# Two-layer modulated backbone: attention, Fourier mixing, gated convolution and MLPs

A Trainium2 kernel in raw Bass, and a series of changes to it. Each change is traced through the code, then its result is given.

The sync engine streams weight slabs of four chunks into `raw` and modulation slabs into `mraw`, while the scalar engine makes a high part and the vector engine a low part of each weight slab. The tensor engine multiplies both parts group by group into PSUM, and the scalar and vector engines add the two halves of each result and apply rotary embedding, softmax, squared ReLU, convolution and normalization. Between weight slabs the vector engine also accumulates modulation units of 16 slabs into `acc`. Most orderings are explicit: an instruction, or the last of a run of them, increments a counting semaphore, and readers and rewriters wait for a count. Most loops over groups are `Fori` loops whose waited counts are computed from the loop index.

## The inputs

The reference program's inputs, by name, type and shape:

~~~text
x: float32 [1, 256, 2048]
c: float32 [1, 2048]
ctx: float32 [1, 256, 2048]
c_ctx: float32 [2048]
w_mod: float32 [2, 2048, 12288]
b_mod: float32 [2, 12288]
norm_gains: float32 [2, 4, 2048]
att_w_in: float32 [1, 2048, 2560]
att_sink: float32 [1, 8]
att_w_out: float32 [1, 2048, 2048]
conv_w_in: float32 [1, 2048, 6144]
conv_w: float32 [1, 3, 2048]
conv_w_out: float32 [1, 2048, 2048]
mlp_w1: float32 [2, 2048, 8192]
mlp_w2: float32 [2, 8192, 2048]
~~~

## The kernel

This version passes the check below. Parts that the changes do not touch are left out, as marked.

~~~python
from contextlib import ExitStack
import concourse.bass as bass
from concourse import mybir
F32 = mybir.dt.float32
F32R = mybir.dt.float32r
ALU = mybir.AluOpType
ACT = mybir.ActivationFunctionType
AX_X = mybir.AxisListType.X
RADD = bass.bass_isa.ReduceOp.add
P = 128
D = 2048
T = 256
KC = D // P
GW = 256
SLOTS = 4
CPS = KC // SLOTS
HEADS, KV_HEADS, HD = 8, 2, 128
GQA = HEADS // KV_HEADS
FOURIER = D // 2
FG = 4
D_FF = 4 * D
QUARTERS = D_FF // D
SCALE = float(HD) ** -0.5
EPS_COL, SEL_COL, TAB_W = 2050, 2048, 2052
HALF = D // 2
UNIT = KC
W_START = 0
START_GROUPS = 16
PG_K, PG_V, PG_Q, PG_F = 0, 2, 4, 8
PG_WO = 12
PG_MLP = (20, 116)
PG_CONV = 84
PG_CO = 108
W_K, W_V = 64, 68
def slab_of(pg):
    return 4 * pg + 56
UNITS = [(0, 2, 0), (0, 2, 1), (0, 4, 0), (0, 4, 1), (0, 3, 0), (0, 3, 1), (0, 5, 0), (0, 5, 1),
# ... lines 38 to 40 left out
def unit_col(u):
    l, v, h = UNITS[u]
    return l * 6 * KC + v * KC + h * (KC // 2)
def backbone_program(nc, x_in, c_in, ctx_in, c_ctx, w_mod, b_mod, gains, att_w_in, sink, att_w_out,
                     conv_w_in, conv_w, conv_w_out, mlp_w1, mlp_w2, tables, out):
    with ExitStack() as ctx:
        def sb(name, shape, dt=F32):
            return ctx.enter_context(nc.sbuf_tensor(name, shape, dt))
        def sem(name):
            return ctx.enter_context(nc.semaphore(name))
# ... lines 51 to 76 left out
        ps = ctx.enter_context(nc.psum_tensor("ps", [P, 8, 512], F32))
# ... lines 78 to 129 left out
        def _(sp):
            def rows(t):
                return t.rearrange("(c p) -> c p", p=P)
            stage = acc[:, 0, :]
            sp.dma_start(tab[:, :], tables).then_inc(tab_landed, 16)
            sp.dma_start(stage[0:16, 0:128], rows(c_in.rearrange("a d -> (a d)"))).then_inc(small_landed, 16)
            sp.dma_start(stage[16:32, 0:128], rows(c_ctx)).then_inc(small_landed, 16)
            sp.dma_start(stage[:, 128:256], gains.rearrange("l g (c p) -> (l g c) p", p=P)).then_inc(small_landed, 16)
            for l in range(2):
                sp.dma_start(stage[0:96, 256 + 128 * l:384 + 128 * l],
                             b_mod[l].rearrange("(c p) -> c p", p=P)).then_inc(small_landed, 16)
            sp.dma_start(stage[0:48, 512:640], conv_w.rearrange("a k (c p) -> (a k c) p", p=P)).then_inc(small_landed, 16)
            sp.dma_start(sinkr[:, :], sink).then_inc(small_landed, 16)
            sp.dma_start(fq[:, :, :].rearrange("p c t -> p (c t)").rearrange("p (a d) -> p a d", a=2),
                         x_in[0].rearrange("(a p) d -> p a d", p=P)).then_inc(x_landed, 16)
            sp.dma_start(y[:, :, :].rearrange("p c t -> p (c t)").rearrange("p (a d) -> p a d", a=2),
                         ctx_in[0].rearrange("(a p) d -> p a d", p=P)).then_inc(ctx_landed, 16)
            def load_slab(w, s, src):
                if not (isinstance(w, int) and w < SLOTS):
                    sp.wait_ge(lo_ready, w - (SLOTS - 1))
                sp.dma_start(raw[:, s, :].rearrange("p (c n) -> p c n", c=CPS), src).then_inc(w_landed[s], 16)
            def w_slab(wt, row0, col0, s):
                return wt[bass.ds(row0 + s * CPS * P, CPS * P), bass.ds(col0, GW)].rearrange("(c p) n -> p c n", p=P)
            def load_unit_slab(m, slot, l, k, col0):
                if not (isinstance(m, int) and m < 2):
                    sp.wait_ge(m_used, m - 1)
                sp.dma_start(mraw[:, slot, :], w_mod[l, bass.ds(k * P, P), bass.ds(col0, HALF)]).then_inc(m_landed[slot], 16)
            def group_and_units(w0, wt, row0, col0, m0, k0, l, mcol, n_m):
                for s in range(SLOTS):
                    if wt is not None:
                        load_slab(w0 + s, s, w_slab(wt, row0, col0, s))
                    for j in range(s * n_m // SLOTS, (s + 1) * n_m // SLOTS):
                        load_unit_slab(m0 + j, j % 2, l, k0 + j, mcol)
            def stage_loads(w0, wt, row0, col0, n, m0, k_per_group, l, mcol, ahead):
                km = k_per_group
                def pair(b):
                    for j in range(2):
                        group_and_units(w0 + b * 8 + 4 * (j + 1), wt, row0, col0 + (b * 2 + (j + 1)) * GW,
                                        m0 + b * (2 * km) + j * km, b * (2 * km) + j * km, l, mcol, km)
                if n == 4:
                    pair(0)
                else:
                    with sp.Fori(0, n // 2 - 1) as b:
                        pair(b)
                b = n // 2 - 1
                group_and_units(w0 + (8 * b + 4), wt, row0, col0 + (2 * b + 1) * GW, m0 + 2 * b * km, 2 * b * km,
                                l, mcol, km)
                group_and_units(w0 + (8 * b + 8), *ahead, m0 + (2 * b + 1) * km, (2 * b + 1) * km, l, mcol, km)
            for hv in range(4):
                col0 = (1 - hv // 2) * D + (hv % 2) * HALF
                for k in range(KC):
                    w = W_START + hv * KC + k
                    load_slab(w, w % SLOTS, w_mod[0, k * P:(k + 1) * P, col0:col0 + HALF].rearrange(
                        "p (c n) -> p c n", c=CPS))
            wi = att_w_in[0]
            for w0, col0 in ((W_K, 2048), (W_V, 2304), (slab_of(PG_Q), 1024)):
                for s in range(SLOTS):
                    load_slab(w0 + s, s, w_slab(wi, 0, col0, s))
            sp.wait_ge(sq_used, 8)
            mcol = lambda un: UNITS[un][1] * D + UNITS[un][2] * HALF
            stage_loads(slab_of(PG_Q), wi, 0, 1024, 4, UNIT * U_Q, 4, 0, mcol(U_Q), (wi, 0, 0))
# ... lines 191 to 194 left out
            wo = att_w_out[0]
            stage_loads(slab_of(PG_WO), wo, 0, 0, 4, UNIT * U_WO, 4, 0, mcol(U_WO), (wo, 0, 4 * GW))
            stage_loads(slab_of(PG_WO + 4), wo, 0, 4 * GW, 4, UNIT * (U_WO + 1), 4, 0, mcol(U_WO + 1),
                        (mlp_w1[0], 0, 0))
            def mlp_loads(l, u0, loop_units, ahead):
                w1, w2 = mlp_w1[l], mlp_w2[l]
                w0 = slab_of(PG_MLP[l])
                def quarter(q, un, n_m, ml, mc1, mc2, nxt):
                    stage_loads(w0 + q * 64, w1, 0, q * D, 8, un * UNIT, n_m, ml, mc1, (w2, q * D, 0))
                    stage_loads(w0 + q * 64 + 32, w2, q * D, 0, 8, un * UNIT + UNIT, n_m, ml, mc2, nxt)
                quarter(0, u0, 2, l, 5 * D, 5 * D + HALF, (w1, 0, D))
                with sp.Fori(0, 2) as q:
                    quarter(q + 1, q * 2 + (u0 + 2), loop_units, 1, q * D, q * D + HALF, (w1, 0, (q + 2) * D))
                quarter(3, u0 + 6, loop_units, 1, 2 * D, 2 * D + HALF, ahead)
            mlp_loads(0, U_MLP0, 2, (conv_w_in[0], 0, 0))
            ci = conv_w_in[0]
            def triple_loads(t, w0, m0, k0, un, nxt_w, nxt_col):
                for j, (wt, col0) in enumerate(((ci, t * GW + D), (ci, t * GW + 2 * D), (nxt_w, nxt_col))):
                    for s in range(SLOTS):
                        load_slab(w0 + (4 * (j + 1) + s), s, w_slab(wt, 0, col0, s))
                        i = 4 * j + s
                        if i % 3 == 2:
                            load_unit_slab(m0 + i // 3, (i // 3) % 2, 1, k0 + i // 3, mcol(un))
# ... lines 218 to 228 left out
            for b in range(4):
                for a in range(2):
                    sp.wait_ge(out_copied, 2 * b + a + 1)
                    sp.dma_start(out[0, a * P:(a + 1) * P, b * 512:(b + 1) * 512],
                                 ff[:, a * D + b * 512:a * D + (b + 1) * 512]).then_inc(out_stored, 16)
            sp.wait_ge(out_stored, 16 * 8)
        @block.tensor
        def _(pe):
# ... lines 237 to 243 left out
            for src, landed, turned, copied, bank in ((ff, x_landed, x_t, x_copied, 4),
                                                      (yf, ctx_landed, ctx_t, ctx_copied, 6)):
                pe.wait_ge(landed, 16)
                for i in range(8):
# ... lines 248 to 253 left out
                    last.then_inc(turned, 1)
            def sums_of_squares(bank, n0):
                for b in range(4):
                    pe.wait_ge(sq_ready, n0 + b + 1)
                    for c in range(4):
                        last = pe.matmul(ps[:, bank, 0:T], ones, sqx_of(n0 + b)[:, c * T:(c + 1) * T],
                                         start=(b == 0 and c == 0), stop=(b == 3 and c == 3))
                    last.then_inc(sq_used, 1)
            def sqx_of(n):
                return mraw[:, n % 2, :] if n < 8 else sqx[n % 2]
# ... lines 264 to 280 left out
            def turn_rows(hv):
                pe.wait_ge(row_copied, hv + 1)
                for c in range(8):
                    last = pe.matmul(ps[:, 7, hv * 16 + 2 * c:hv * 16 + 2 * c + 2], row[hv % 2][:, c * P:(c + 1) * P], sel,
                                     start=True, stop=True)
                last.then_inc(row_t, 1)
# ... lines 287 to 298 left out
            def group(pg, w0, src, banks, input_waits, src2=None):
                if not (isinstance(pg, int) and pg < 2):
                    pe.wait_ge(sum_done, pg - 1)
                for s in range(SLOTS):
                    pe.wait_ge(lo_ready, w0 + (s + 1))
                    for sm_, n in input_waits(s):
                        pe.wait_ge(sm_, n)
                    for c in range(CPS):
# ... lines 307 to 314 left out
                        if c == CPS - 1:
                            last.then_inc(slab_used, 1)
            u_waits = lambda base, per=1: (lambda s: [(u_ready, base + per * CPS * (s + 1))])
            group(PG_K, W_K, u, (0, 1, 2, 3), u_waits(0, 2), h)
            group(PG_V, W_V, u, (4, 5, 6, 7), lambda s: [], h)
            def stage_groups(pg0, n, src, input_waits):
                with pe.Fori(0, n // 2) as b:
                    for j in range(2):
                        pg = b * 2 + (pg0 + j)
                        group(pg, b * 8 + slab_of(pg0 + j), src, (2 * j, 2 * j + 1), input_waits)
            stage_groups(PG_Q, 4, u, lambda s: [])
            stage_groups(PG_F, 4, u, lambda s: [])
            pe.wait_ge(sum_done, PG_WO)
            pe.wait_ge(rope_step, 4 * 5)
            def scores(un):
                hd, qt = divmod(un, 2)
                if un >= 3:
                    pe.wait_ge(p_ready, un - 2)
                pe.matmul(ps[:, un % 3, :], fq[:, 8 + hd, qt * P:(qt + 1) * P], kT[:, hd // GQA, :],
                          start=True, stop=True).then_inc(s_done, 1)
            def turn_probs(un):
                pe.wait_ge(pn_ready, un + 1)
                if un >= 2:
                    pe.wait_ge(pt_copied, un - 1)
                for kt in range(4):
                    last = pe.transpose(ps[:, 4 + un % 2, kt * P:(kt + 1) * P], prob[un % 2][:, kt * P:(kt + 1) * P],
                                        ident)
                last.then_inc(pt_done, 1)
            def values(hd):
                pe.wait_ge(pt_copied, 2 * hd + 2)
                if hd >= 2:
                    pe.wait_ge(o_ready, hd - 1)
                for kt in range(4):
                    last = pe.matmul(ps[:, 6, (hd % 2) * T:(hd % 2 + 1) * T],
                                     v[:, kt, (hd // GQA) * HD:(hd // GQA + 1) * HD], probT[hd % 2][:, kt, :],
                                     start=(kt == 0), stop=(kt == 3))
                last.then_inc(pv_done, 1)
            def channel_dft(g):
                for a in range(2):
                    if 2 * g + a >= 1:
                        pe.wait_ge(fa_copied, 2 * (2 * g + a))
                    for kc in range(2):
                        last = pe.matmul(ps[:, 3, :], fq[:, 2 * g + kc, a * P:(a + 1) * P], dft[:, kc, :],
                                         start=(kc == 0), stop=(kc == 1))
                    last.then_inc(fa_done, 1)
# ... lines 360 to 391 left out
            def boundary_sums(j, n_sq):
                pe.wait_ge(ssq_done, 8 * (j + 1))
                for m in range(2):
                    last = pe.matmul(ps[:, 6, 0:T], ones, ssq[:, m, :], start=(m == 0), stop=(m == 1))
                last.then_inc(norm_sum, 1)
                if n_sq:
                    sums_of_squares(7, 8 + 4 * j)
            def mlp_groups(l):
                pg0 = PG_MLP[l]
                u0 = (32, 64)[l]
                h0 = 32 * l
                def quarter(q):
                    for part, src in ((0, u), (1, h)):
                        waits = u_waits(u0) if part == 0 else (lambda s: [(h_ready, q * 8 + (h0 + 2 * (s + 1)))])
                        with pe.Fori(0, 4) as b:
                            for j in range(2):
                                pg = q * 16 + b * 2 + (pg0 + 8 * part + j)
                                group(pg, q * 64 + b * 8 + (slab_of(pg0) + 32 * part + 4 * j), src,
                                      (2 * j, 2 * j + 1), waits)
# ... lines 411 to 437 left out
        def _(act):
            def hi(w, s):
                act.wait_ge(w_landed[s], w * 4 + (16 - 4 * s) if not isinstance(w, int) else 16 * (w // SLOTS + 1))
                if not (isinstance(w, int) and w < SLOTS):
                    act.wait_ge(slab_used, w - (SLOTS - 1))
                act.activation(whi[:, s, :], raw[:, s, :], ACT.Copy).then_inc(hi_ready, 1)
            def his(w0):
                for s in range(SLOTS):
                    hi(w0 + s, s)
# ... lines 447 to 455 left out
            def square(n, src):
                if n >= 2:
                    act.wait_ge(sq_used, n - 1)
                dst = mraw[:, n % 2, :] if n < 8 else sqx[n % 2]
                act.activation(dst, src, ACT.Square).then_inc(sq_ready, 1)
            def root(dst, bank):
                act.activation(dst, ps[:, bank, 0:T], ACT.Sqrt, bias=eps, scale=1.0 / D).then_inc(sd_ready, 1)
# ... lines 463 to 471 left out
            for g in range(4):
                his(4 * g)
            act.wait_ge(x_copied, 8)
            square(0, xf[:, 0:1024])
            square(1, xf[:, 1024:2048])
# ... lines 477 to 501 left out
            def modulated_hi(n, dst, mt, shift):
                act.wait_ge(u_scaled, n + 1)
                act.activation(dst, mt, ACT.Identity, bias=shift).then_inc(u_hi, 1)
# ... lines 505 to 509 left out
            def right_half(pg, bank, w_end):
                act.wait_ge(slab_used, w_end)
                if not (isinstance(pg, int) and pg == 0):
                    act.wait_ge(sum_done, pg)
                act.activation(tmp[:, :, :], ps[:, bank:bank + 2, T:2 * T], ACT.Copy).then_inc(b_copied, 1)
            his(W_V)
# ... lines 516 to 519 left out
            right_half(3, 6, W_V + 4)
            def stage(pg0, n, after, q=None, last=False):
                w0 = slab_of(pg0)
                with act.Fori(0, n // 2) as b:
                    for j in range(2):
                        pg, w = b * 2 + (pg0 + j), b * 8 + (w0 + 4 * j)
                        if q is not None:
                            pg, w = q * 16 + pg, q * 64 + w
                        his(w + 4)
                        right_half(pg, 2 * j, w + 4)
                        after(pg, b * 2 + j)
            stage(PG_Q, 4, lambda pg, i: None)
            stage(PG_F, 4, lambda pg, i: None)
            def probabilities(un):
                hd = un // 2
                act.wait_ge(negm_ready, un + 1)
                if un >= 2:
                    act.wait_ge(pt_done, un - 1)
                act.activation(sm[:, 2, un:un + 1], nsink[:, 0, hd:hd + 1], ACT.Exp, bias=sm[:, 1, un:un + 1])
                act.activation(prob[un % 2], ps[:, un % 3, :], ACT.Exp, bias=sm[:, 1, un:un + 1], scale=SCALE,
                               accum_out=sm[:, 3, un:un + 1]).then_inc(p_ready, 1)
            def probs_turned(un):
                hd, qt = divmod(un, 2)
                act.wait_ge(pt_done, un + 1)
                if hd >= 2:
                    act.wait_ge(pv_done, hd - 1)
                act.activation(probT[hd % 2][:, :, qt * P:(qt + 1) * P],
                               ps[:, 4 + un % 2, :].rearrange("p (k q) -> p k q", k=4), ACT.Copy).then_inc(pt_copied, 1)
            probabilities(0)
            for un in range(2 * HEADS):
# ... lines 550 to 561 left out
                if un % 4 == 2:
                    g = un // 4
                    act.wait_ge(fb_done, g + 1)
                    act.activation(u[:, 2 * g:2 * g + 2, 0:T], ps[:, 7, :].rearrange("p (c t) -> p c t", c=2),
                                   ACT.Copy).then_inc(fb_hi, 1)
                if un % 2 == 0 and un >= 2:
                    hd = un // 2 - 1
                    act.wait_ge(pv_done, hd + 1)
                    act.activation(u[:, 8 + hd, 0:T], ps[:, 6, (hd % 2) * T:(hd % 2 + 1) * T], ACT.Copy).then_inc(o_hi, 1)
            hd = HEADS - 1
            act.wait_ge(pv_done, HEADS)
            act.activation(u[:, 8 + hd, 0:T], ps[:, 6, (hd % 2) * T:(hd % 2 + 1) * T], ACT.Copy).then_inc(o_hi, 1)
            def y_squares(pg, i):
                act.wait_ge(sum_done, pg + 1)
                act.activation(sq, y[:, bass.ds(i * 2, 2), :], ACT.Square).then_inc(ysq_ready, 1)
            def boundary(j, shift):
                act.wait_ge(norm_sum, j + 1)
                root(stat[:, 0, :], 6)
                if shift is None:
                    return
                for b in range(4):
                    act.wait_ge(x_step, 4 * j + b + 1)
                    square(8 + 4 * j + b, xf[:, b * 1024:(b + 1) * 1024])
                act.wait_ge(sq_used, 12 + 4 * j)
                root(stat[:, 2, :], 7)
                act.wait_ge(mod_ready, MOD_NEEDED[j])
                for c in range(KC):
                    modulated_hi(32 + 16 * j + c, u[:, c, 0:T], ff[:, (12 + c % 4) * T:(13 + c % 4) * T],
                                 vt[:, shift + c:shift + c + 1])
            def mlp(l):
                pg0 = PG_MLP[l]
                def h_high(q):
                    def f(pg, i):
                        act.wait_ge(relu2_ready, q * 8 + i + (32 * l + 1))
                        act.activation(h[:, bass.ds(i * 2, 2), 0:T], relu2, ACT.Copy).then_inc(h_hi, 1)
                    return f
                def quarter(q, after2):
                    stage(pg0, 8, h_high(q), q)
                    stage(pg0 + 8, 8, after2, q)
                quarter(0, lambda pg, i: None)
                with act.Fori(0, 2) as q:
                    quarter(q + 1, lambda pg, i: None)
                if l == 0:
                    quarter(3, y_squares)
                else:
                    stage(pg0, 8, h_high(3), 3)
                    stage_end(pg0 + 8, y_squares)
            def stage_end(pg0, after):
                w0 = slab_of(pg0) + 192
                pg0 += 48
                with act.Fori(0, 3) as b:
                    for j in range(2):
                        his(b * 8 + (w0 + 4 * j + 4))
                        right_half(b * 2 + (pg0 + j), 2 * j, b * 8 + (w0 + 4 * j + 4))
                        after(b * 2 + (pg0 + j), b * 2 + j)
                his(w0 + 28)
                right_half(pg0 + 6, 0, w0 + 28)
                after(pg0 + 6, 6)
                right_half(pg0 + 7, 2, w0 + 32)
                after(pg0 + 7, 7)
            stage(PG_WO, 8, y_squares)
            boundary(0, 3 * KC)
            mlp(0)
            boundary(1, 6 * KC)
            with act.Fori(0, 8) as t:
                for j in range(3):
                    pg, w = t * 3 + (PG_CONV + j), t * 12 + (slab_of(PG_CONV) + 4 * j)
                    his(w + 4)
                    right_half(pg, 2 * j, w + 4)
                act.wait_ge(conv_step, t * 5 + 5)
                act.activation(h[:, bass.ds(t * 2, 2), 0:T], cv, ACT.Copy).then_inc(v_hi, 1)
            stage(PG_CO, 8, y_squares)
            boundary(2, 6 * KC + 3 * KC)
            mlp(1)
            boundary(3, None)
            for n in range(8):
                b, a = divmod(n, 2)
                act.wait_ge(out_t, n + 1)
                act.activation(ff[:, a * D + b * 512:a * D + (b + 1) * 512], ps[:, n % 4, :], ACT.Copy).then_inc(out_copied, 1)
        @block.vector
        def _(dve):
            def lo(w, s):
                dve.wait_ge(hi_ready, w + 1)
                dve.tensor_tensor(wlo[:, s, :], raw[:, s, :], whi[:, s, :], ALU.subtract).then_inc(lo_ready, 1)
            def los(w0):
                for s in range(SLOTS):
                    lo(w0 + s, s)
            def unit_slab(m, un, k):
                slot, first_unit = m_slot(m), isinstance(un, int) and un == 0
                dve.wait_ge(m_landed[slot], m * 8 + (16 - 8 * slot) if not isinstance(m, int) else 16 * (m // 2 + 1))
                dve.wait_ge(acc_zeroed, un + 1)
                if not first_unit:
                    dve.wait_ge(m_used, m)
                a = acc[:, unit_parity[0], :]
                dve.scalar_tensor_tensor(out=a, in0=mraw[:, slot, :], scalar=cs[:, bass.ds(k, 1)], in1=a,
                                         op0=ALU.mult, op1=ALU.add).then_inc(m_used, 1)
                if first_unit:
                    dve.wait_ge(m_used, m + 1)
            m_parity, unit_parity = [0], [0]
            def m_slot(m):
                return m % 2 if isinstance(m, int) else m_parity[0]
            def unit_slabs(m0, un, k0, js, parity):
                for j in js:
                    m_parity[0], unit_parity[0] = j % 2, parity
                    unit_slab(m0 + j, un, k0 + j)
            def finish_unit(un, col):
                dve.wait_ge(unit_masked, un + 1)
                if not (isinstance(un, int) and un == 0):
                    dve.wait_ge(mod_ready, un)
                dve.tensor_reduce(t8[:, :], red[:, :].rearrange("p (c f) -> p c f", f=P), AX_X,
                                  ALU.add).then_inc(unit_read, 1)
                dve.wait_ge(unit_read, un + 1)
                dve.tensor_tensor(vt[:, bass.ds(col, KC // 2)], t8[:, :], bT[:, bass.ds(col, KC // 2)],
                                  ALU.add).then_inc(mod_ready, 1)
            dve.memset(u[:, :, 0:128].bitcast(F32), 0.0).then_inc(crs_zero, 1)
# ... lines 677 to 688 left out
            for i in range(8):
                dve.wait_ge(x_t, i + 1)
                dve.tensor_copy(x[:, 2 * i:2 * i + 2, :],
                                ps[:, 4 + i % 2, :].rearrange("p (c t) -> p c t", c=2)).then_inc(x_copied, 1)
            dve.wait_ge(crs_hi, 1)
            dve.tensor_tensor(u[:, :, 2:4], cs[:, :].rearrange("p (w k) -> p k w", w=2), u[:, :, 0:2],
                              ALU.subtract).then_inc(crs_lo, 1)
            def reciprocal_root(n, i):
                dve.wait_ge(sd_ready, n)
                dve.reciprocal(stat[:, i + 1, :], stat[:, i, :]).then_inc(rstd_ready, 1)
                dve.wait_ge(rstd_ready, n)
# ... lines 700 to 708 left out
            def both(a):
                return a.unsqueeze(2).broadcast_to([P, KC, 2])
            def pairs(a):
                return a.rearrange("p (c w) -> p c w", w=2)
            dve.wait_ge(row_t, 4)
            dve.tensor_tensor(pairs(modc[:, 0, :]), pairs(ps[:, 7, 0:32]), both(bT[:, KC:2 * KC]),
                              ALU.add).then_inc(modc_step, 1)
            dve.tensor_tensor(pairs(modc[:, 1, :]), pairs(ps[:, 7, 32:64]), both(bT[:, 0:KC]),
                              ALU.add).then_inc(modc_step, 1)
            dve.wait_ge(modc_step, 2)
            dve.scalar_tensor_tensor(out=pairs(modc[:, 0, :]), in0=pairs(modc[:, 0, :]), scalar=1.0,
                                     in1=both(gT[:, 0:KC]), op0=ALU.add, op1=ALU.mult).then_inc(modc_step, 1)
            dve.wait_ge(modc_step, 3)
            def modulate(n0, items):
                def scaled(i):
                    src, dst, mt, gs, shift, rstd = items[i]
                    if n0 + i >= 4:
                        dve.wait_ge(u_ready, n0 + i - 3)
                    dve.scalar_tensor_tensor(out=mt, in0=src, scalar=gs, in1=rstd, op0=ALU.mult,
                                             op1=ALU.mult).then_inc(u_scaled, 1)
                scaled(0)
                for i, (src, dst, mt, gs, shift, rstd) in enumerate(items):
                    if i + 1 < len(items):
                        scaled(i + 1)
                    dve.wait_ge(u_scaled, n0 + i + 1)
                    dve.wait_ge(u_hi, n0 + i + 1)
                    dve.scalar_tensor_tensor(out=dst[:, T:2 * T], in0=mt, scalar=shift, in1=dst[:, 0:T],
                                             op0=ALU.add, op1=ALU.subtract).then_inc(u_ready, 1)
            items = []
            for c in range(KC):
                for w, (src, dst) in enumerate(((x, u), (fq, h))):
                    n = 2 * c + w
                    items.append((src[:, c, :], dst[:, c, :], yf[:, (n % 4) * T:(n % 4 + 1) * T],
                                  modc[:, 0, n:n + 1], modc[:, 1, n:n + 1], stat[:, 1 + 2 * w, :]))
            dve.wait_ge(x_copied, 8)
            modulate(0, items)
            def add_halves(pg, bank, dst):
                dve.wait_ge(b_copied, pg + 1)
                dve.tensor_tensor(dst, ps[:, bank:bank + 2, 0:T], tmp[:, :, :], ALU.add).then_inc(sum_done, 1)
            def rope(pg, r, dst):
                dve.wait_ge(sum_done, pg + 1)
                for a, b in ((0, 32), (32, 0), (64, 96), (96, 64)):
                    last = dve.tensor_copy(qsw[a:a + 32], qs[b:b + 32])
                last.then_inc(rope_step, 1)
                dve.wait_ge(rope_step, r * 4 + 1)
                dve.tensor_tensor(qs, qs, cosT.unsqueeze(1).broadcast_to([P, 2, T]), ALU.mult).then_inc(rope_step, 1)
                dve.tensor_tensor(qsw, qsw, sinT.unsqueeze(1).broadcast_to([P, 2, T]), ALU.mult).then_inc(rope_step, 1)
# ... lines 756 to 764 left out
            add_halves(3, 6, vsum[:, :, T:2 * T])
            def stage(pg0, n, un, n_m, take, q=None, u_par=0):
                w0 = slab_of(pg0)
                with dve.Fori(0, n // 2) as b:
                    for j in range(2):
                        pg, w = b * 2 + (pg0 + j), b * 8 + (w0 + 4 * j + 4)
                        if q is not None:
                            pg, w = q * 16 + pg, q * 64 + w
                        for s in range(SLOTS):
                            lo(w + s, s)
                            js = range(s * n_m // SLOTS, (s + 1) * n_m // SLOTS)
                            if js:
                                unit_slabs(un * UNIT + (b * (2 * n_m) + j * n_m), un, b * (2 * n_m) + j * n_m, js, u_par)
                        take(pg, 2 * j, b * 2 + j)
            def take_q(pg, bank, i):
                add_halves(pg, bank, qs)
                rope(pg, i + 1, fq[:, bass.ds(i * 2 + 8, 2), :])
# ... lines 782 to 798 left out
            def normalize(un):
                dve.wait_ge(p_ready, un + 1)
                col = slice(un, un + 1)
                dve.tensor_tensor(sm[:, 4, col], sm[:, 3, col], sm[:, 2, col], ALU.add).then_inc(den_ready, 1)
                dve.wait_ge(den_ready, un + 1)
                dve.reciprocal(sm[:, 4, col], sm[:, 4, col]).then_inc(rden_ready, 1)
                dve.wait_ge(rden_ready, un + 1)
                dve.tensor_scalar(prob[un % 2], prob[un % 2], sm[:, 4, col], None, ALU.mult).then_inc(pn_ready, 1)
            def o_low(hd):
                dve.wait_ge(o_hi, hd + 1)
                dve.tensor_tensor(u[:, 8 + hd, T:2 * T], ps[:, 6, (hd % 2) * T:(hd % 2 + 1) * T], u[:, 8 + hd, 0:T],
                                  ALU.subtract).then_inc(o_ready, 1)
            row_max(0)
            row_max(1)
            for un in range(2 * HEADS):
# ... lines 814 to 818 left out
                if un % 4 == 2:
                    g = un // 4
                    dve.wait_ge(fb_hi, g + 1)
                    dve.tensor_tensor(u[:, 2 * g:2 * g + 2, T:2 * T], ps[:, 7, :].rearrange("p (c t) -> p c t", c=2),
                                      u[:, 2 * g:2 * g + 2, 0:T], ALU.subtract).then_inc(f_ready, 1)
                if un % 2 == 0 and un >= 2:
                    o_low(un // 2 - 1)
                if un == 6:
                    finish_unit(1, unit_col(1))
                if un == 14:
                    finish_unit(2, unit_col(2))
            o_low(HEADS - 1)
            def zero_squares(j):
                dve.memset(ssq, 0.0).then_inc(ssq_zeroed, 1)
                dve.wait_ge(ssq_zeroed, j + 1)
            def add_squares(n, j):
                dve.wait_ge(ysq_ready, n + 1)
                dve.tensor_tensor(ssq, ssq, sq, ALU.add).then_inc(ssq_done, 1)
                dve.wait_ge(ssq_done, n + 1)
            def take_y(j):
                def f(pg, bank, i):
                    add_halves(pg, bank, y[:, bass.ds(i * 2, 2), :])
                    add_squares(i + 8 * j, j)
                return f
            zero_squares(0)
            stage(PG_WO, 4, U_WO, 4, take_y(0), u_par=0)
            finish_unit(3, unit_col(3))
            def take_y_second(j):
                def f(pg, bank, i):
                    add_halves(pg, bank, y[:, bass.ds(i * 2 + 8, 2), :])
                    add_squares(i + (8 * j + 4), j)
                return f
            stage(PG_WO + 4, 4, U_WO + 1, 4, take_y_second(0), u_par=1)
            finish_unit(4, unit_col(4))
            def boundary(j, gate, gain, scale, gain2, shift, last_unit):
                if last_unit is not None:
                    finish_unit(last_unit, unit_col(last_unit))
                dve.wait_ge(mod_ready, MOD_NEEDED[j])
                dve.tensor_tensor(der[:, 0, :], vt[:, gate:gate + KC], gT[:, gain:gain + KC],
                                  ALU.mult).then_inc(der_step, 1)
                if scale is not None:
                    dve.scalar_tensor_tensor(out=der[:, 1, :], in0=vt[:, scale:scale + KC], scalar=1.0,
                                             in1=gT[:, gain2:gain2 + KC], op0=ALU.add,
                                             op1=ALU.mult).then_inc(der_step, 1)
                dve.wait_ge(der_step, 2 * j + (2 if scale is not None else 1))
                reciprocal_root(3 + 2 * j, 0)
                def scale_y(b):
                    for c in range(4 * b, 4 * b + 4):
                        last = dve.scalar_tensor_tensor(out=y[:, c, :], in0=y[:, c, :], scalar=der[:, 0, c:c + 1],
                                                        in1=stat[:, 1, :], op0=ALU.mult, op1=ALU.mult)
                    last.then_inc(y_scaled, 1)
                scale_y(0)
                for b in range(4):
                    if b < 3:
                        scale_y(b + 1)
                    dve.wait_ge(y_scaled, 4 * j + b + 1)
                    dve.tensor_tensor(x[:, 4 * b:4 * b + 4, :], x[:, 4 * b:4 * b + 4, :], y[:, 4 * b:4 * b + 4, :],
                                      ALU.add).then_inc(x_step, 1)
                if scale is None:
                    return
                reciprocal_root(4 + 2 * j, 2)
                dve.wait_ge(x_step, 4 * j + 4)
                modulate(32 + 16 * j, [(x[:, c, :], u[:, c, :], ff[:, (12 + c % 4) * T:(13 + c % 4) * T],
                                        der[:, 1, c:c + 1], vt[:, shift + c:shift + c + 1], stat[:, 3, :])
                                       for c in range(KC)])
            def mlp(l, u0, loop_units):
                pg0 = PG_MLP[l]
                def take_h(q):
                    def f(pg, bank, i):
                        n = q * 8 + i + 32 * l
                        add_halves(pg, bank, tsum)
                        dve.wait_ge(sum_done, pg + 1)
                        dve.scalar_tensor_tensor(out=relu2, in0=tsum, scalar=0.0, in1=tsum, op0=ALU.max,
                                                 op1=ALU.mult).then_inc(relu2_ready, 1)
                        dve.wait_ge(h_hi, n + 1)
                        dve.wait_ge(relu2_ready, n + 1)
                        dve.tensor_tensor(h[:, bass.ds(i * 2, 2), T:2 * T], relu2, h[:, bass.ds(i * 2, 2), 0:T],
                                          ALU.subtract).then_inc(h_ready, 1)
                        dve.wait_ge(h_ready, n + 1)
                    return f
                def add_to_y(q):
                    def f(pg, bank, i):
                        n = q * 8 + i + (24 * l - 8)
                        yi = y[:, bass.ds(i * 2, 2), :]
                        dve.wait_ge(b_copied, pg + 1)
                        dve.tensor_tensor(yi, ps[:, bank:bank + 2, 0:T], yi, ALU.add).then_inc(y_part, 1)
                        dve.wait_ge(y_part, n + 1)
                        dve.tensor_tensor(yi, tmp[:, :, :], yi, ALU.add).then_inc(sum_done, 1)
                    return f
                def quarter(q, un, n_m, col, take2, first=False):
                    stage(pg0, 8, un, n_m, take_h(q), q, 0)
                    if n_m and not first:
                        finish_unit(un - 1, col - 8)
                    stage(pg0 + 8, 8, un + 1, n_m, take2, q, 1)
                    if n_m:
                        finish_unit(un, col)
                quarter(0, u0, 2, unit_col(u0), lambda pg, bank, i: add_halves(pg, bank, y[:, bass.ds(i * 2, 2), :]),
                        first=True)
                with dve.Fori(0, 2) as q:
                    quarter(q + 1, q * 2 + (u0 + 2), loop_units, q * KC + unit_col(8), add_to_y(q + 1))
                def take_last(pg, bank, i):
                    add_to_y(3)(pg, bank, i)
                    add_squares(i + (8 + 16 * l), 1 + 2 * l)
                stage(pg0, 8, u0 + 6, loop_units, take_h(3), 3, 0)
                if loop_units:
                    finish_unit(u0 + 5, unit_col(u0 + 5))
                else:
                    finish_unit(u0 + 1, unit_col(u0 + 1))
                zero_squares(1 + 2 * l)
                if l == 0:
                    stage(pg0 + 8, 8, u0 + 7, loop_units, take_last, 3, 1)
                    finish_unit(u0 + 6, unit_col(u0 + 6))
                    return
                pg1, w1 = pg0 + 56, slab_of(pg0 + 56)
                with dve.Fori(0, 3) as b:
                    for j in range(2):
                        los(b * 8 + (w1 + 4 * j + 4))
                        take_last(b * 2 + (pg1 + j), 2 * j, b * 2 + j)
                los(w1 + 28)
                take_last(pg1 + 6, 0, 6)
                take_last(pg1 + 7, 2, 7)
# ... lines 940 to 946 left out
            def triples(t0, un, u_par):
                with dve.Fori(0, 4) as t:
                    tt = t + t0
                    for j, dst in enumerate((cgb, cgc, cxv)):
                        pg = t * 3 + (PG_CONV + 3 * t0 + j)
                        w = t * 12 + (slab_of(PG_CONV) + 12 * t0 + 4 * j + 4)
                        for s in range(SLOTS):
                            lo(w + s, s)
                            i = 4 * j + s
                            if i % 3 == 2:
                                unit_slabs(un * UNIT + t * 4, un, t * 4, (i // 3,), u_par)
                        add_halves(pg, 2 * j, dst)
                    step = t * 5 + 5 * t0
                    dve.wait_ge(sum_done, t * 3 + (PG_CONV + 3 * t0 + 3))
                    dve.tensor_tensor(zpad[:, :, 1:T + 1], cgc, cxv, ALU.mult).then_inc(conv_step, 1)
                    dve.wait_ge(conv_step, step + 1)
                    for tap, first, wait in ((1, 1, 2), (0, 0, 3), (2, 2, 4)):
                        for m in range(2):
                            z = zpad[:, m, first:first + T]
                            w_tap = cwT[:, bass.ds(t * 2 + (tap * KC + 2 * t0 + m), 1)]
                            if tap == 1:
                                last = dve.tensor_scalar(cy[:, m, :], z, w_tap, None, ALU.mult)
                            else:
                                last = dve.scalar_tensor_tensor(out=cy[:, m, :], in0=z, scalar=w_tap, in1=cy[:, m, :],
                                                                op0=ALU.mult, op1=ALU.add)
                        last.then_inc(conv_step, 1)
                        dve.wait_ge(conv_step, step + wait)
                    dve.tensor_tensor(cv, cgb, cy, ALU.mult).then_inc(conv_step, 1)
                    dve.wait_ge(conv_step, step + 5)
                    dve.wait_ge(v_hi, tt + 1)
                    dve.tensor_tensor(h[:, bass.ds(t * 2 + 2 * t0, 2), T:2 * T], cv, h[:, bass.ds(t * 2 + 2 * t0, 2), 0:T],
                                      ALU.subtract).then_inc(conv_ready, 1)
                    dve.wait_ge(conv_ready, tt + 1)
            triples(0, U_CONV, 0)
            finish_unit(13, unit_col(13))
            triples(4, U_CONV + 1, 1)
            finish_unit(14, unit_col(14))
            zero_squares(2)
            stage(PG_CO, 4, U_CO, 4, take_y(2), u_par=0)
            finish_unit(15, unit_col(15))
            stage(PG_CO + 4, 4, U_CO + 1, 4, take_y_second(2), u_par=1)
            finish_unit(16, unit_col(16))
            boundary(2, L1 + 2 * KC, G1 + KC, L1 + 4 * KC, G1 + 2 * KC, L1 + 3 * KC, 17)
            mlp(1, U_MLP1, 0)
            boundary(3, L1 + 5 * KC, G1 + 3 * KC, None, None, None, None)
        @block.gpsimd
        def _(pool):
# ... lines 994 to 997 left out
            for un in range(len(UNITS)):
                pool.wait_ge(m_used, UNIT * (un + 1))
                if un:
                    pool.wait_ge(unit_read, un)
# ... lines 1002 to 1007 left out
MOD_NEEDED = (6, 13, 18, 20)
# ... lines 1009 to 1032 left out
_INS = ["x", "c", "ctx", "c_ctx", "w_mod", "b_mod", "norm_gains", "att_w_in", "att_sink", "att_w_out", "conv_w_in",
        "conv_w", "conv_w_out", "mlp_w1", "mlp_w2"]
def kernel(**inputs):
# ... lines 1036 to 1042 left out
    args = [nc.dram_tensor(n, a.shape, _mybir.dt.from_np(a.dtype), kind="ExternalInput").ap()
            for n, a in arrays.items()]
    args.append(nc.dram_tensor("out_0_dram", (1, T, D), F32, kind="ExternalOutput").ap())
# ... lines 1046 to 1049 left out
~~~

## The check

Each version is built for the chip and then run in the instruction-level simulator with its race detector on. The run must end, and the outputs must be finite and agree with the reference within bounds. A version can fail by a data race (a PSUM bank conflict among them), a semaphore race, a deadlock, NaN or inf, wrong values, a read of memory that it has not written, or a refusal by the build. The simulator fills memory that was never written with NaN and refuses most reads of bytes that still belong to an earlier tile.

## Change 1, to the kernel above

~~~diff
--- before.py
+++ after.py
@@ -740,7 +740,6 @@
                     n = 2 * c + w
                     items.append((src[:, c, :], dst[:, c, :], yf[:, (n % 4) * T:(n % 4 + 1) * T],
                                   modc[:, 0, n:n + 1], modc[:, 1, n:n + 1], stat[:, 1 + 2 * w, :]))
-            dve.wait_ge(x_copied, 8)
             modulate(0, items)
             def add_halves(pg, bank, dst):
                 dve.wait_ge(b_copied, pg + 1)
@@ -833,8 +832,8 @@
                 dve.wait_ge(ssq_zeroed, j + 1)
             def add_squares(n, j):
                 dve.wait_ge(ysq_ready, n + 1)
+                dve.wait_ge(ssq_done, n)
                 dve.tensor_tensor(ssq, ssq, sq, ALU.add).then_inc(ssq_done, 1)
-                dve.wait_ge(ssq_done, n + 1)
             def take_y(j):
                 def f(pg, bank, i):
                     add_halves(pg, bank, y[:, bass.ds(i * 2, 2), :])
~~~

The change deletes the vector engine's `x_copied` wait before `modulate(0, items)` and, in `add_squares`, replaces the `ssq_done` wait after the add with one before it, for a count one lower. Two things are to be checked: whether the copies into `x` have finished before `modulate` reads it, and whether each add has finished reading `sq` before `y_squares` writes it again.

The eight `dve.tensor_copy` instructions that fill `x` and the multiply in `scaled(0)` that reads it run on one engine. Between them are issued the subtract into `u[:, :, 2:4]` and three instructions that increment `modc_step`, and `dve.wait_ge(modc_step, 3)` stands ahead of `modulate`. The Trainium skill, page "VectorE: DVE Perf Modes", states that a stale same-engine read disappears with a semaphore or one intervening instruction; both lie here, so `x` is complete.

Add n now returns without its own wait. The next square is written behind `act.wait_ge(sum_done, pg + 1)` for the next group, and that count comes from `add_halves` or the second add of `add_to_y`, both issued after add n on a strict FIFO queue. Four `lo` subtracts and four multiply-adds lie between in the `PG_WO` and `PG_CO` stages, and `add_to_y` awaits `y_part` as well. Add n has therefore finished reading `sq`.

For `ssq`, add n awaits n earlier adds, and `zero_squares` awaits its memset. Eight increments per boundary still reach `8 * (j + 1)`.

Verdict: it passes the check.

Result: the version passed the check.

## Change 2, to the kernel above

~~~diff
--- before.py
+++ after.py
@@ -894,7 +894,6 @@
                         dve.wait_ge(relu2_ready, n + 1)
                         dve.tensor_tensor(h[:, bass.ds(i * 2, 2), T:2 * T], relu2, h[:, bass.ds(i * 2, 2), 0:T],
                                           ALU.subtract).then_inc(h_ready, 1)
-                        dve.wait_ge(h_ready, n + 1)
                     return f
                 def add_to_y(q):
                     def f(pg, bank, i):
@@ -976,7 +975,6 @@
                     dve.wait_ge(v_hi, tt + 1)
                     dve.tensor_tensor(h[:, bass.ds(t * 2 + 2 * t0, 2), T:2 * T], cv, h[:, bass.ds(t * 2 + 2 * t0, 2), 0:T],
                                       ALU.subtract).then_inc(conv_ready, 1)
-                    dve.wait_ge(conv_ready, tt + 1)
             triples(0, U_CONV, 0)
             finish_unit(13, unit_col(13))
             triples(4, U_CONV + 1, 1)
~~~

The change deletes the vector engine's `h_ready` wait at the end of `take_h` and its `conv_ready` wait at the end of each pass of `triples`. Two things are to be checked: whether the subtract that reads `relu2` has finished before the next `take_h` call overwrites it, and whether the subtract that reads `cv` has finished before the next pass overwrites it.

Each `take_h` call reads `relu2` in its last subtract. The next call begins with `add_halves(pg, bank, tsum)`, which increments `sum_done`, and then executes `dve.wait_ge(sum_done, pg + 1)` before the instruction that writes `relu2`. That `add_halves` is issued after the subtract on a strict FIFO queue, with four `lo` subtracts between them, so its count arrives only when the subtract has finished reading. The scalar engine's copy out of `relu2` was already complete, because the subtract itself stood behind `dve.wait_ge(h_hi, n + 1)`.

In `triples` the subtract that reads `cv` is the last instruction of a pass. The next pass issues twelve `lo` subtracts, three `add_halves`, the product into `zpad` and three taps, and awaits `step + 1` through `step + 4` on `conv_step` before it writes `cv`. All four counts come from vector instructions behind the subtract. The scalar engine's read of `cv` ended before `dve.wait_ge(v_hi, tt + 1)` let that subtract start. `h_ready` and `conv_ready` are still incremented once per call and once per pass.

Verdict: it passes the check.

Result: the version passed the check.

## Change 3, to the kernel above

~~~diff
--- before.py
+++ after.py
@@ -722,8 +722,6 @@
             def modulate(n0, items):
                 def scaled(i):
                     src, dst, mt, gs, shift, rstd = items[i]
-                    if n0 + i >= 4:
-                        dve.wait_ge(u_ready, n0 + i - 3)
                     dve.scalar_tensor_tensor(out=mt, in0=src, scalar=gs, in1=rstd, op0=ALU.mult,
                                              op1=ALU.mult).then_inc(u_scaled, 1)
                 scaled(0)
~~~

The change deletes the `u_ready` wait that `scaled` makes in `modulate` before it writes its `mt` slot from the fifth item on. Two things are to be checked: whether the subtract that read a slot four items earlier has finished before `scaled` rewrites it, and whether the scalar engine's `modulated_hi` has finished reading that slot by then.

Items use four `mt` slots in turn, so `scaled(4)` rewrites the slot that subtract 0 read. Step 0 ends with subtract 0; step 1 issues `scaled(2)`; step 2 executes `dve.wait_ge(u_scaled, n0 + i + 1)` with i = 2, which is the count of `scaled(2)`; step 3 issues `scaled(4)`. The instruction awaited in step 2 was issued after subtract 0 on a strict FIFO queue, so subtract 0 has finished. The same distances hold for every item k and subtract k - 4.

The first four items of `modulate` in `boundary` 1 and 2 reuse slots of the previous one in `ff`. `dve.wait_ge(x_step, 4 * j + 4)` stands before that call, and the add it awaits was issued after all earlier subtracts.

`modulated_hi` reads the slot and then increments `u_hi`. Subtract k - 4 is issued only behind `dve.wait_ge(u_hi, n0 + i + 1)` for that item. `scaled(k)` comes later in the same instruction stream, so the scalar engine's read is already complete when the slot is rewritten.

Verdict: it passes the check.

Result: the version passed the check.

## Change 4, to the kernel above

~~~diff
--- before.py
+++ after.py
@@ -647,16 +647,14 @@
                 for s in range(SLOTS):
                     lo(w0 + s, s)
             def unit_slab(m, un, k):
-                slot, first_unit = m_slot(m), isinstance(un, int) and un == 0
+                slot = m_slot(m)
                 dve.wait_ge(m_landed[slot], m * 8 + (16 - 8 * slot) if not isinstance(m, int) else 16 * (m // 2 + 1))
                 dve.wait_ge(acc_zeroed, un + 1)
-                if not first_unit:
+                if not (isinstance(m, int) and m == 0):
                     dve.wait_ge(m_used, m)
                 a = acc[:, unit_parity[0], :]
                 dve.scalar_tensor_tensor(out=a, in0=mraw[:, slot, :], scalar=cs[:, bass.ds(k, 1)], in1=a,
                                          op0=ALU.mult, op1=ALU.add).then_inc(m_used, 1)
-                if first_unit:
-                    dve.wait_ge(m_used, m + 1)
             m_parity, unit_parity = [0], [0]
             def m_slot(m):
                 return m % 2 if isinstance(m, int) else m_parity[0]
~~~

The change drops unit 0's special case in `unit_slab`, so that its multiply-adds wait on `m_used` beforehand, like those of other units, instead of afterwards. Two things are to be checked: whether every multiply-add into `acc` starts only after the previous one has finished, and whether everything that reads `acc` or refills `mraw` after unit 0 is still ordered behind it through `m_used`.

Every multiply-add of one unit reads and writes the same `acc` half and increments `m_used` once. In unit 0, slab m now waits for `m_used` to reach m before it starts. Slab 0 needs no count: its wait is skipped for the integer 0, or asks for 0 when m is a loop expression. Slab 1 asks for 1, which is the increment of slab 0, and slab 15 asks for 15. Each addition therefore starts after the previous one has completed, and slab 0 still stands behind `dve.wait_ge(acc_zeroed, un + 1)`.

After unit 0 the count is 16. The Pool engine waits for `UNIT * (un + 1)`, which is 16 for un = 0, so all sixteen additions are in `acc` when it proceeds. The first multiply-add of unit 1 also waits for 16.

For `mraw`, `load_unit_slab` refills a slot with slab m after `sp.wait_ge(m_used, m - 1)`. The slot's earlier slab is m - 2, whose addition brings the count to m - 1. These consumers never depended on a wait in the vector stream; the increments they count are unchanged.

Verdict: it passes the check.

Result: the version passed the check.

## Change 5, on top of change 4

~~~diff
--- before.py
+++ after.py
@@ -162,15 +162,10 @@
                         load_unit_slab(m0 + j, j % 2, l, k0 + j, mcol)
             def stage_loads(w0, wt, row0, col0, n, m0, k_per_group, l, mcol, ahead):
                 km = k_per_group
-                def pair(b):
+                with sp.Fori(0, n // 2 - 1) as b:
                     for j in range(2):
                         group_and_units(w0 + b * 8 + 4 * (j + 1), wt, row0, col0 + (b * 2 + (j + 1)) * GW,
                                         m0 + b * (2 * km) + j * km, b * (2 * km) + j * km, l, mcol, km)
-                if n == 4:
-                    pair(0)
-                else:
-                    with sp.Fori(0, n // 2 - 1) as b:
-                        pair(b)
                 b = n // 2 - 1
                 group_and_units(w0 + (8 * b + 4), wt, row0, col0 + (2 * b + 1) * GW, m0 + 2 * b * km, 2 * b * km,
                                 l, mcol, km)
@@ -571,9 +566,16 @@
             hd = HEADS - 1
             act.wait_ge(pv_done, HEADS)
             act.activation(u[:, 8 + hd, 0:T], ps[:, 6, (hd % 2) * T:(hd % 2 + 1) * T], ACT.Copy).then_inc(o_hi, 1)
-            def y_squares(pg, i):
-                act.wait_ge(sum_done, pg + 1)
-                act.activation(sq, y[:, bass.ds(i * 2, 2), :], ACT.Square).then_inc(ysq_ready, 1)
+            def y_squares(n0):
+                def f(pg, i):
+                    act.wait_ge(sum_done, pg + 1)
+                    if n0:
+                        act.wait_ge(ssq_done, i + n0)
+                    else:
+                        act.wait_ge(ssq_zeroed, 1)
+                        act.wait_ge(ssq_done, i)
+                    act.activation(sq, y[:, bass.ds(i * 2, 2), :], ACT.Square).then_inc(ysq_ready, 1)
+                return f
             def boundary(j, shift):
                 act.wait_ge(norm_sum, j + 1)
                 root(stat[:, 0, :], 6)
@@ -602,10 +604,10 @@
                 with act.Fori(0, 2) as q:
                     quarter(q + 1, lambda pg, i: None)
                 if l == 0:
-                    quarter(3, y_squares)
+                    quarter(3, y_squares(8))
                 else:
                     stage(pg0, 8, h_high(3), 3)
-                    stage_end(pg0 + 8, y_squares)
+                    stage_end(pg0 + 8, y_squares(24))
             def stage_end(pg0, after):
                 w0 = slab_of(pg0) + 192
                 pg0 += 48
@@ -619,7 +621,7 @@
                 after(pg0 + 6, 6)
                 right_half(pg0 + 7, 2, w0 + 32)
                 after(pg0 + 7, 7)
-            stage(PG_WO, 8, y_squares)
+            stage(PG_WO, 8, y_squares(0))
             boundary(0, 3 * KC)
             mlp(0)
             boundary(1, 6 * KC)
@@ -630,7 +632,7 @@
                     right_half(pg, 2 * j, w + 4)
                 act.wait_ge(conv_step, t * 5 + 5)
                 act.activation(h[:, bass.ds(t * 2, 2), 0:T], cv, ACT.Copy).then_inc(v_hi, 1)
-            stage(PG_CO, 8, y_squares)
+            stage(PG_CO, 8, y_squares(16))
             boundary(2, 6 * KC + 3 * KC)
             mlp(1)
             boundary(3, None)
@@ -831,8 +833,8 @@
                 dve.wait_ge(ssq_zeroed, j + 1)
             def add_squares(n, j):
                 dve.wait_ge(ysq_ready, n + 1)
+                dve.wait_ge(ssq_done, n)
                 dve.tensor_tensor(ssq, ssq, sq, ALU.add).then_inc(ssq_done, 1)
-                dve.wait_ge(ssq_done, n + 1)
             def take_y(j):
                 def f(pg, bank, i):
                     add_halves(pg, bank, y[:, bass.ds(i * 2, 2), :])
@@ -886,13 +888,13 @@
                         n = q * 8 + i + 32 * l
                         add_halves(pg, bank, tsum)
                         dve.wait_ge(sum_done, pg + 1)
+                        dve.wait_ge(h_ready, n)
                         dve.scalar_tensor_tensor(out=relu2, in0=tsum, scalar=0.0, in1=tsum, op0=ALU.max,
                                                  op1=ALU.mult).then_inc(relu2_ready, 1)
                         dve.wait_ge(h_hi, n + 1)
                         dve.wait_ge(relu2_ready, n + 1)
                         dve.tensor_tensor(h[:, bass.ds(i * 2, 2), T:2 * T], relu2, h[:, bass.ds(i * 2, 2), 0:T],
                                           ALU.subtract).then_inc(h_ready, 1)
-                        dve.wait_ge(h_ready, n + 1)
                     return f
                 def add_to_y(q):
                     def f(pg, bank, i):
@@ -969,12 +971,12 @@
                                                                 op0=ALU.mult, op1=ALU.add)
                         last.then_inc(conv_step, 1)
                         dve.wait_ge(conv_step, step + wait)
+                    dve.wait_ge(conv_ready, tt)
                     dve.tensor_tensor(cv, cgb, cy, ALU.mult).then_inc(conv_step, 1)
                     dve.wait_ge(conv_step, step + 5)
                     dve.wait_ge(v_hi, tt + 1)
                     dve.tensor_tensor(h[:, bass.ds(t * 2 + 2 * t0, 2), T:2 * T], cv, h[:, bass.ds(t * 2 + 2 * t0, 2), 0:T],
                                       ALU.subtract).then_inc(conv_ready, 1)
-                    dve.wait_ge(conv_ready, tt + 1)
             triples(0, U_CONV, 0)
             finish_unit(13, unit_col(13))
             triples(4, U_CONV + 1, 1)
~~~

The change always emits the pair loop of `stage_loads` as `sp.Fori`, adds `ssq_done` and `ssq_zeroed` waits to `y_squares`, and moves three trailing vector-engine waits ahead of later writes. Two things are to be checked: whether the `m_used` counts that `load_unit_slab` awaits inside the loop can all be reached, and whether `sq`, `relu2` and `cv` are rewritten only after their readers finish.

With n = 4 the loop makes `n // 2 - 1` = 1 trip, and with four slabs per group it issues m0 to m0 + 7, the same loads in the same order as `pair(0)`. The guard `isinstance(m, int) and m < 2` is there to exempt slabs 0 and 1 of unit 0. Any later slab awaits the additions of slabs up to m - 2, all loaded before it.

`y_squares` awaits `ssq_done` of i plus 0, 8, 16 or 24. That sum is the n of the matching `add_squares`, so `sq` is rewritten after adds 0 to n - 1. Add n needs square n and add n - 1, so no circle forms.

`relu2` is written after `h_ready` reaches n, which counts every earlier subtract, and `cv` after `conv_ready` reaches `tt`, likewise. The scalar engine's reads end before each subtract, through the `h_hi` and `v_hi` waits.

Verdict: it passes the check.

Result: the version passed the check.

## Change 6, on top of change 5

~~~diff
--- before.py
+++ after.py
@@ -722,8 +722,6 @@
             def modulate(n0, items):
                 def scaled(i):
                     src, dst, mt, gs, shift, rstd = items[i]
-                    if n0 + i >= 4:
-                        dve.wait_ge(u_ready, n0 + i - 3)
                     dve.scalar_tensor_tensor(out=mt, in0=src, scalar=gs, in1=rstd, op0=ALU.mult,
                                              op1=ALU.mult).then_inc(u_scaled, 1)
                 scaled(0)
@@ -740,7 +738,6 @@
                     n = 2 * c + w
                     items.append((src[:, c, :], dst[:, c, :], yf[:, (n % 4) * T:(n % 4 + 1) * T],
                                   modc[:, 0, n:n + 1], modc[:, 1, n:n + 1], stat[:, 1 + 2 * w, :]))
-            dve.wait_ge(x_copied, 8)
             modulate(0, items)
             def add_halves(pg, bank, dst):
                 dve.wait_ge(b_copied, pg + 1)
@@ -888,7 +885,6 @@
                         n = q * 8 + i + 32 * l
                         add_halves(pg, bank, tsum)
                         dve.wait_ge(sum_done, pg + 1)
-                        dve.wait_ge(h_ready, n)
                         dve.scalar_tensor_tensor(out=relu2, in0=tsum, scalar=0.0, in1=tsum, op0=ALU.max,
                                                  op1=ALU.mult).then_inc(relu2_ready, 1)
                         dve.wait_ge(h_hi, n + 1)
@@ -971,7 +967,6 @@
                                                                 op0=ALU.mult, op1=ALU.add)
                         last.then_inc(conv_step, 1)
                         dve.wait_ge(conv_step, step + wait)
-                    dve.wait_ge(conv_ready, tt)
                     dve.tensor_tensor(cv, cgb, cy, ALU.mult).then_inc(conv_step, 1)
                     dve.wait_ge(conv_step, step + 5)
                     dve.wait_ge(v_hi, tt + 1)
~~~

The change deletes four vector-engine waits: `u_ready` in `scaled`, `x_copied` before `modulate(0, items)`, `h_ready` in `take_h` and `conv_ready` in `triples`. Two things are to be checked: whether `modulate` reads finished `x` data and rewrites each `mt` slot only after its earlier subtract, and whether `relu2` and `cv` are rewritten only after the subtracts that read them have finished.

`dve.wait_ge(modc_step, 3)` stays ahead of `modulate(0, items)`. The instruction it awaits is a vector instruction issued after all eight copies into `x`, with other vector work between, and the queue is strict FIFO, so `x` is finished. For the `mt` slots, subtract k - 4 is followed by `scaled(k - 2)`, whose `u_scaled` count is awaited in step k - 2, one step before `scaled(k)` is issued. The subtract is therefore done, and the `u_hi` wait ahead of it had already ended the scalar engine's read. For the first four items of a later call, `dve.wait_ge(x_step, 4 * j + 4)` awaits an add issued after all earlier subtracts.

In `take_h` the previous subtract of `relu2` is followed by four `lo` subtracts and the next `add_halves` into `tsum`. `dve.wait_ge(sum_done, pg + 1)` awaits that addition before `relu2` is written, and its count comes only after the subtract.

In `triples` the product into `zpad` and the three taps follow the previous pass's subtract, and counts `step + 1` to `step + 4` of `conv_step` are all awaited before `cv` is written. The `h_hi` and `v_hi` waits cover the scalar engine's reads of both buffers.

Verdict: it passes the check.

Result: the version passed the check.

## Change 7, on top of change 5

~~~diff
--- before.py
+++ after.py
@@ -833,8 +833,8 @@
                 dve.wait_ge(ssq_zeroed, j + 1)
             def add_squares(n, j):
                 dve.wait_ge(ysq_ready, n + 1)
-                dve.wait_ge(ssq_done, n)
                 dve.tensor_tensor(ssq, ssq, sq, ALU.add).then_inc(ssq_done, 1)
+                dve.wait_ge(ssq_done, n + 1)
             def take_y(j):
                 def f(pg, bank, i):
                     add_halves(pg, bank, y[:, bass.ds(i * 2, 2), :])
@@ -888,7 +888,6 @@
                         n = q * 8 + i + 32 * l
                         add_halves(pg, bank, tsum)
                         dve.wait_ge(sum_done, pg + 1)
-                        dve.wait_ge(h_ready, n)
                         dve.scalar_tensor_tensor(out=relu2, in0=tsum, scalar=0.0, in1=tsum, op0=ALU.max,
                                                  op1=ALU.mult).then_inc(relu2_ready, 1)
                         dve.wait_ge(h_hi, n + 1)
~~~

The change moves the `ssq_done` wait in `add_squares` back behind the add, with the count one higher, and deletes the `h_ready` wait before `take_h` writes `relu2`. Two things are to be checked: whether the `ssq_done` counts still order each add against `y_squares` and the previous add, and whether the subtract reading `relu2` has finished before the next `take_h` call overwrites it.

Add n increments `ssq_done` to n + 1, and the vector engine waits for that count before it leaves `add_squares`. The next add, n + 1, therefore starts with `ssq` complete, and the first add of each set of eight follows the `ssq_zeroed` wait of `zero_squares`. `y_squares` keeps its wait for `ssq_done` of i plus `n0`, the number of adds before square n. Square n needs add n - 1, and add n needs square n through `dve.wait_ge(ysq_ready, n + 1)`; the trailing wait needs only add n itself. The order is a chain, and `sq` is never rewritten under a running add.

In `take_h` the subtract that reads `relu2` ends a call. Before the next write of `relu2` come four `lo` subtracts, `add_halves(pg, bank, tsum)` and `dve.wait_ge(sum_done, pg + 1)`. The awaited count belongs to an addition issued after the subtract on a strict FIFO queue, so the subtract has finished. The scalar engine had finished its copy of `relu2` before that subtract, behind `dve.wait_ge(h_hi, n + 1)`.

Verdict: it passes the check.

Result: the version passed the check.
